# A change to a kernel

A Trainium2 kernel in Tile. Each change is traced through the code before it is run; then its result is given, and at the end why.

## The inputs

From the reference program:

~~~python
D_MODEL = 1024
BATCH = 1
SEQ = 1024
DEPTH = 1
DEC_BATCH = 8
DEC_SEQ = 4
PAST_LEN = 8192
PAGE_SIZE = 128
D_MIX = 2 * D_MODEL
S5_WIDTH = D_MIX // 4
S5_GROUP = 16
S5_GROUPS = S5_WIDTH // S5_GROUP
S5_STATE = 64
SSD_WIDTH = D_MIX - S5_WIDTH
SSD_HEAD_DIM = 64
SSD_HEADS = SSD_WIDTH // SSD_HEAD_DIM
SSD_GROUPS = 4
SSD_STATE = 128
SSD_CONV = 4
SSD_CHUNK = 128
SSD_XBC = SSD_WIDTH + 2 * SSD_GROUPS * SSD_STATE
IN_WIDTH = S5_WIDTH + SSD_WIDTH + SSD_XBC + SSD_HEADS
D_FF = ((8 * D_MODEL // 3 + 255) // 256) * 256
EPS = 1e-6
kernel_name = "hymba_s5_ssd_macaron_step"
_first_inputs = setup_inputs
_narrow_inputs = setup_inputs
~~~

The reference program's inputs, by name, type and shape:

~~~text
x_prompt: float32 [1, 1024, 1024]
x_sample: float32 [8, 4, 1024]
state_s5_re: float32 [1, 8, 32, 64]
state_s5_im: float32 [1, 8, 32, 64]
state_ssd: float32 [1, 8, 24, 64, 128]
state_conv: float32 [1, 8, 3, 2560]
ffn1_norm: float32 [1, 1024]
ffn1_w_gate: float32 [1, 1024, 2816]
ffn1_w_up: float32 [1, 1024, 2816]
ffn1_w_down: float32 [1, 2816, 1024]
mix_norm: float32 [1, 1024]
w_in: float32 [1, 1024, 4632]
s5_lambda_re: float32 [1, 32, 64]
s5_lambda_im: float32 [1, 32, 64]
s5_log_step: float32 [1, 32]
s5_b_re: float32 [1, 32, 64, 16]
s5_b_im: float32 [1, 32, 64, 16]
s5_c_re: float32 [1, 32, 16, 64]
s5_c_im: float32 [1, 32, 16, 64]
s5_d: float32 [1, 32, 16]
s5_w_glu: float32 [1, 512, 512]
s5_b_glu: float32 [1, 512]
ssd_conv_w: float32 [1, 4, 2560]
ssd_conv_b: float32 [1, 2560]
ssd_dt_bias: float32 [1, 24]
ssd_a_log: float32 [1, 24]
ssd_d: float32 [1, 24]
ssd_norm: float32 [1, 1536]
w_out: float32 [1, 2048, 1024]
ffn2_norm: float32 [1, 1024]
ffn2_w_gate: float32 [1, 1024, 2816]
ffn2_w_up: float32 [1, 1024, 2816]
ffn2_w_down: float32 [1, 2816, 1024]
final_norm: float32 [1024]
~~~

## The kernel

This version passes the check below. Parts that the changes do not touch are left out, as marked.

~~~python
from collections import deque
from contextlib import ExitStack
import numpy as np
import concourse.bass as bass
import concourse.tile as tile
from concourse import mybir
F32 = mybir.dt.float32
F32R = mybir.dt.float32r
I32 = mybir.dt.int32
AF = mybir.ActivationFunctionType
ALU = mybir.AluOpType
PSUM = bass.MemoryType.PSUM
DRAM = bass.MemoryType.DRAM
T = 1056
TP = 1024
BW = 352
BLOCKS = [(0, BW), (BW, BW), (2 * BW, BW)]
KD = 8
NH = 22
G4 = 4
NG5 = 32
NPAIR = 16
EPS = 1e-6
RND = 12582912.0
ADD, SUB, MUL = ALU.add, ALU.subtract, ALU.mult
class Slots:
    def __init__(self, pool, n, shape, dt, name):
        self.free = [pool.tile(shape, dt, name=f"{name}{i}") for i in range(n)]
    def get(self):
        return self.free.pop(0)
    def put(self, *t):
        self.free.extend(t)
class Build:
    def __init__(self, tc, a, o):
        self.tc, self.nc, self.a, self.o = tc, tc.nc, a, o
        self.bg = [deque(), deque()]
        self.since = [0, 0]
    def tt(self, out, x, y, op, eng=None):
        (eng or self.nc.vector).tensor_tensor(out, x, y, op=op)
    def ts(self, out, x, s1, op0, s2=None, op1=None, eng=None):
        e = eng or self.nc.vector
        if s2 is None:
            e.tensor_scalar(out, x, s1, None, op0=op0)
        else:
            e.tensor_scalar(out, x, s1, s2, op0=op0, op1=op1)
    def stt(self, out, x, s, y, op0, op1):
        self.nc.vector.scalar_tensor_tensor(out, x, s, y, op0=op0, op1=op1)
    def act(self, out, x, f, **k):
        self.nc.scalar.activation(out, x, f, **k)
    def cmul(self, outr, outi, ar, ai, br, bi, t1, t2):
        self.tt(t1, ai, bi, MUL)
        self.tt(t2, ar, br, MUL)
        self.tt(outr, t2, t1, SUB)
        self.tt(t1, ar, bi, MUL)
        self.tt(t2, ai, br, MUL)
        self.tt(outi, t1, t2, ADD)
    def later(self, gap, fn, q=0):
        self.bg[q].append((gap, fn))
    def tick(self):
        for q in range(2):
            self.since[q] += 1
            while self.bg[q] and self.since[q] >= self.bg[q][0][0]:
                _, fn = self.bg[q].popleft()
                self.since[q] = 0
                fn()
    def flush(self, q=0):
        while self.bg[q]:
            self.bg[q].popleft()[1]()
        self.since[q] = 0
    def bank(self):
        t = self.ring.popleft()
        self.ring.append(t)
        return t
    def abank(self):
        t = self.aring.popleft()
        self.aring.append(t)
        return t
# ... lines 78 to 99 left out
    def w_next(self):
        i = self.wi
        self.wi += 1
        self.w_pump()
        return i, self.wt[i]
    def w_done(self, i):
        self.wsp_free.put(*self.wt.pop(i))
    def dense(self, w, base, rhs, evac, kmajor=False, blocks=BLOCKS, M=128, step=None):
        nc = self.nc
        wh, wl = w
        K = len(rhs)
        step = M if step is None else step
        ps = {}
        def unit(k, b):
            c0, n = blocks[b]
            if k == 0:
                ps[b] = self.bank()
            p = ps[b][0:M, 0:n]
            kc = slice(base + k * step, base + k * step + M)
            xh, xl = rhs[k][0][:, c0:c0 + n], rhs[k][1][:, c0:c0 + n]
            nc.tensor.matmul(p, wh[:, kc], xh, start=(k == 0), stop=False)
            nc.tensor.matmul(p, wh[:, kc], xl, start=False, stop=False)
            nc.tensor.matmul(p, wl[:, kc], xh, start=False, stop=(k == K - 1))
            if k == K - 1:
                evac(b, c0, n, p)
            self.tick()
        if kmajor:
            for k in range(K):
                for b in range(len(blocks)):
                    unit(k, b)
        else:
            for b in range(len(blocks)):
                for k in range(K):
                    unit(k, b)
    def norm_tile(self, k, wcol, sq):
        x = self.x[k]
        hi, lo = self.xn[k]
        w = wcol[:, k:k + 1]
        self.act(hi, x, AF.Copy, scale=w)
        self.stt(lo, x, w, hi.bitcast(F32), MUL, SUB)
        if k == 0:
            self.act(self.acc, x, AF.Square)
        else:
            self.act(sq, x, AF.Square)
            self.tt(self.acc, self.acc, sq, ADD, self.nc.gpsimd)
    def rs_col(self, sums, n, y):
        nc = self.nc
        ps = self.abank()
        for c in range(9):
            m = min(128, T - c * 128)
            nc.tensor.matmul(ps[0:m, c:c + 1], sums[:, c * 128:c * 128 + m], self.ones[:, 0:1], start=True, stop=True)
        v, t = self.rv, self.rt
        nc.vector.memset(v, 1.0)
        self.ts(v[:, 0:8], ps[:, 0:8], 1.0 / n, MUL, EPS, ADD)
        self.ts(v[0:32, 8:9], ps[0:32, 8:9], 1.0 / n, MUL, EPS, ADD)
        self.act(t, v, AF.Sqrt)
        nc.vector.reciprocal(y, t)
        for _ in range(2):
            self.tt(t, y, y, MUL)
            self.tt(t, t, v, MUL)
            self.ts(t, t, -0.5, MUL, 1.5, ADD)
            self.tt(y, y, t, MUL)
    def rs_row(self, y, d):
        nc = self.nc
        ps = self.abank()
        nc.tensor.transpose(ps[0:9, 0:128], y, self.ident)
        nc.vector.tensor_copy(self.rr, ps[0:9, 0:128])
        nc.sync.dma_start(d, self.rr)
    def rs_load(self, d, dst):
        row = d.rearrange("a b -> (a b)")[0:T].rearrange("(o t) -> o t", o=1)
        self.nc.sync.dma_start(dst, row.broadcast_to([128, T]))
    def rs_steps(self, n, y, d, dst, gap0=14):
        self.later(gap0, lambda: self.rs_col(self.acc, n, y))
        self.later(3, lambda: self.rs_row(y, d))
        if dst is not None:
            self.later(0, lambda: self.rs_load(d, dst))
    def ffn(self, first, fin=None, last=None):
        nc = self.nc
        H = {}
        def gate_up(h):
            G = self.G
            i, w = self.w_next()
            def ev_gate(b, c0, n, p):
                c = slice(c0, c0 + n)
                g = self.tmp()
                self.tt(g[:, 0:n], p, self.rs[:, c], MUL)
                self.act(G[:, c], g[:, 0:n], AF.Silu)
                self.tt(G[:, c], G[:, c], self.rs[:, c], MUL, nc.gpsimd)
# ... lines 188 to 191 left out
            def ev_up(b, c0, n, p):
                c = slice(c0, c0 + n)
                g = self.tmp()
                self.tt(g[:, 0:n], p, G[:, c], MUL)
                self.act(hh[:, c], g[:, 0:n], AF.Copy)
                self.tt(hl[:, c], g[:, 0:n], hh[:, c].bitcast(F32), SUB)
# ... lines 198 to 206 left out
                    def ev(b, c0, n, p, m=m):
                        x = self.x[m][:, c0:c0 + n]
                        self.stt(x, p, 0.5, x, MUL, ADD)
# ... lines 210 to 224 left out
        else:
            down([NH - 2, NH - 1])
    def tmp(self):
        t = self.tb.popleft()
        self.tb.append(t)
        return t
    def ffn_pool(self, st):
        P = st.enter_context(self.tc.tile_pool(name="ffn", bufs=1))
        self.H = Slots(P, 6, [128, T], F32R, "h")
        self.G = P.tile([128, T], F32, name="G")
        self.sq = P.tile([128, T], F32, name="sq")
        return P
    def build(self):
        tc, nc, a, o = self.tc, self.nc, self.a, self.o
        with ExitStack() as st:
            st.enter_context(tc.manual_schedule())
            P = st.enter_context(tc.tile_pool(name="all", bufs=1))
            self.D = st.enter_context(tc.tile_pool(name="dram", bufs=1, space=DRAM))
            pp = st.enter_context(tc.tile_pool(name="pp", bufs=1, space=PSUM))
            banks = [pp.tile([128, 512], F32, name=f"b{i}") for i in range(8)]
            self.ring, self.aring = deque(banks[0:6]), deque(banks[6:8])
            self.banks = banks
            xn = Slots(P, 16, [128, T], F32R, "xn")
            self.xn = [(xn.get(), xn.get()) for _ in range(KD)]
            self.x = [P.tile([128, T], F32, name=f"x{k}") for k in range(KD)]
            self.rs = P.tile([128, T], F32, name="rs")
            self.acc = P.tile([128, T], F32, name="acc")
            self.wraw_free = Slots(P, 2, [128, 1024], F32, "wr")
            self.wsp_free = Slots(P, 6, [128, 1024], F32R, "ws")
            self.tb = deque([P.tile([128, 384], F32, name=f"tb{i}") for i in range(4)])
            self.ident = P.tile([128, 128], F32, name="ident")
            self.ones = P.tile([128, 128], F32, name="ones")
            self.nrm = P.tile([128, 4, 8], F32, name="nrm")
            self.rv, self.rt = P.tile([128, 9], F32, name="rv"), P.tile([128, 9], F32, name="rt")
            self.ry, self.rr = P.tile([128, 9], F32, name="ry"), P.tile([9, 128], F32, name="rr")
            self.rsd = [self.D.tile([9, 128], F32, name=f"rsd{i}") for i in range(7)]
            self.r8, self.a4 = P.tile([128, NPAIR], F32, name="r8"), P.tile([128, 2, NPAIR], F32, name="a4")
            self.wseq, self.wd, self.wp, self.wi, self.wraw, self.wt = self.weights(), 0, 0, 0, {}, {}
            nc.scalar.dma_start(self.nrm, a["nrm"])
            for k in range(KD):
                nc.scalar.dma_start(self.x[k], a["x"][:, k, :])
            nc.vector.memset(self.ones, 1.0)
            nc.gpsimd.affine_select(self.ident, self.ones, pattern=[[-1, 128]], compare_op=ALU.is_equal, fill=0.0,
                                    base=0, channel_multiplier=1)
            with ExitStack() as ph:
                F = self.ffn_pool(ph)
                self.w_pump()
                for k in range(KD):
                    self.norm_tile(k, self.nrm[:, 0], self.sq)
                self.rs_steps(1024, self.ry, self.rsd[0], self.rs)
                self.ffn(lambda: self.s5_prep(F), lambda m: self.norm_tile(m, self.nrm[:, 1], self.sq))
                self.flush()
            self.mixer()
            with ExitStack() as ph:
                self.ffn_pool(ph)
                self.rs_steps(1024, self.ry, self.rsd[6], self.rs)
                self.ffn(None, None, self.final)
    def final(self, rhs):
# ... lines 283 to 285 left out
        def finish(b):
# ... lines 287 to 289 left out
            nc.tensor.matmul(ps[:, 0:n], self.ones, self.acc[:, c], start=True, stop=True)
            v, y, t = self.acc[:, c], self.rs[:, c], self.tmp()[:, 0:n]
            self.ts(v, ps[:, 0:n], 1.0 / 1024, MUL, EPS, ADD)
            self.act(y, v, AF.Abs_reciprocal_sqrt)
# ... lines 294 to 298 left out
            for m in range(KD):
                x = self.x[m][:, c]
                self.tt(x, x, y, MUL, nc.gpsimd if m % 3 == 2 else nc.vector)
                nc.sync.dma_start(self.o["y"][:, m, c], x)
        for b in range(3):
# ... lines 304 to 306 left out
                def ev(_, c0, n, p, m=m):
                    x = self.x[m][:, c]
                    self.stt(x, p, 0.5, x, MUL, ADD)
                    t = self.acc[:, c] if m == 0 else self.tmp()[:, 0:n]
                    self.act(t, x, AF.Square)
                    if m:
                        self.tt(self.acc[:, c], self.acc[:, c], t, ADD, nc.gpsimd)
                    self.act(x, x, AF.Copy, scale=self.nrm[:, 3, m:m + 1])
# ... lines 315 to 323 left out
        def ffn(f):
            gu, dn = a["gu" + f], a["dn" + f]
            s = []
            for n in range(NH // 2):
                s += [gu[2 * n, 0], gu[2 * n, 1]]
                if n:
                    s += [dn[n - 1, 0], dn[n - 1, 1]]
                s += [gu[2 * n + 1, 0], gu[2 * n + 1, 1]]
            return s + [dn[NH // 2 - 1, 0], dn[NH // 2 - 1, 1]]
# ... lines 333 to 339 left out
    def s5_prep(self, F):
        nc, a, D = self.nc, self.a, self.D
        L = self.later
        f = lambda name, *s, dt=F32: F.tile([128, *s], dt, name=name)
# ... lines 344 to 346 left out
        dsk = F.tile([16, NG5], F32, name="dsk")
# ... lines 348 to 354 left out
        kt = F.tile([16, 4, 240], F32, name="kt")
        kd = F.tile([16, 4, 16], F32, name="kd")
        e8 = f("e8", 2, NPAIR)
        tab = f("tab", 2, 2, 128)
        self.dV = D.tile([128, NPAIR, 2, 128], F32, name="dV")
        self.dW = D.tile([128, NPAIR, 2, 128], F32, name="dW")
        self.dT = D.tile([128, NG5, 128], F32, name="dT")
        self.dTab = D.tile([128, NPAIR, 2, 128], F32, name="dTab")
        tt, ts, stt = self.tt, self.ts, self.stt
        V = {}
        def new():
            return tiny.popleft()
        def free(*t):
            tiny.extend(t)
# ... lines 369 to 383 left out
        self.i32 = f("i32", 16, dt=I32)
        def load():
            nc.sync.dma_start(par, a["s5p"])
            nc.sync.dma_start(dsk, a["s5d"])
            nc.gpsimd.memset(kt, 0.0)
        def mag():
            V["step"] = new()
            exp_(V["step"], lst)
            x, V["mag"] = new(), new()
            tt(x, lre, V["step"], MUL)
            exp_(V["mag"], x)
            free(x)
# ... lines 396 to 471 left out
        def coef():
# ... lines 473 to 489 left out
            R, I = (t[:, :, None].broadcast_to(sh) for t in (fr, fi))
# ... lines 491 to 508 left out
        def kern(sl):
# ... lines 510 to 520 left out
            sh = [16, 4, 16]
            tt(kd, self.ident[0:16, None, 0:16].broadcast_to(sh), dsk[:, 4 * sl:4 * sl + 4, None].broadcast_to(sh), MUL)
            tt(kt[:, :, 112:128], kt[:, :, 112:128], kd, ADD)
            for s in range(8):
                nc.sync.dma_start(self.dT[16 * s:16 * s + 16, 4 * sl:4 * sl + 4], kt[:, :, 16 * s:16 * s + 128])
        def doubleus(sl):
            s2 = slice(2 * sl, 2 * sl + 2)
            sh = [128, 2, 8, 16]
            v = lambda t: t[:, s2, None, :].broadcast_to(sh)
            aR, aI = (t[:, s2, 0:8, None].broadcast_to(sh) for t in (pwr, pwi))
            q = lambda t: t[:, 0:256].rearrange("p (g n h) -> p g n h", g=2, n=8)
            self.cmul(wr, wi, v(bbr), v(bbi), aR, aI, q(t1), q(t2))
        def turn(sl):
            ps = self.abank()
            for i in range(2):
                for j, t in enumerate((wr, wi)):
                    nc.tensor.transpose(ps[:, (2 * i + j) * 128:(2 * i + j + 1) * 128],
                                        t[:, i].rearrange("p n h -> p (n h)"), self.ident)
            self.act(we.rearrange("p i j c -> p (i j c)"), ps, AF.Copy)
            nc.sync.dma_start(self.dW[:, 2 * sl:2 * sl + 2], we)
        def table(sl, part):
# ... lines 542 to 546 left out
            for n in ((1, 2, 4, 8, 16), (32, 64))[part]:
                sh = [128, 2, n]
                u1, u2 = (t[:, 0:2 * n].rearrange("p (g n) -> p g n", n=n) for t in (t1, t2))
                bR, bI = (t[:, :, n - 1:n].broadcast_to(sh) for t in (c, s))
                self.cmul(c[:, :, n:2 * n], s[:, :, n:2 * n], c[:, :, 0:n], s[:, :, 0:n], bR, bI, u1, u2)
            if part == 1:
                u1, u2 = (t[:, 0:256].rearrange("p (g n) -> p g n", g=2) for t in (t1, t2))
                self.unit(c, s, u1, u2)
                nc.sync.dma_start(self.dTab[:, s2], tab)
        L(6, load)
        for fn in (mag, angle, quadrant, powers, coef):
            L(16, fn)
# ... lines 559 to 561 left out
            for part in range(2):
                L(12, lambda sl=sl, part=part: table(sl, part))
    def unit(self, c, s, u1, u2):
        self.tt(u1, c, c, MUL)
        self.tt(u2, s, s, MUL)
        self.tt(u1, u1, u2, ADD)
        self.ts(u1, u1, -0.5, MUL, 1.5, ADD)
        self.tt(c, c, u1, MUL)
        self.tt(s, s, u1, MUL)
    def mixer(self):
        tc, nc, a, o, D = self.tc, self.nc, self.a, self.o, self.D
        L = self.later
        self.ring, self.aring = deque(self.banks[0:4]), deque(self.banks[4:8])
        self.dU = D.tile([128, NG5, 144], F32, name="dU")
        self.dY = D.tile([512, 8, 136], F32, name="dY")
        self.dC = D.tile([4, 5, 128, T], F32, name="dC")
        self.dZ = D.tile([4, 3, 128, T], F32, name="dZ")
        self.dO = D.tile([4, 3, 128, T], F32, name="dO")
        self.dA = D.tile([9, 24, 128], F32, name="dA")
        with ExitStack() as st:
            M = st.enter_context(tc.tile_pool(name="m1", bufs=1))
            f = lambda name, *s: M.tile([128, *s], F32, name=name)
            self.raw, self.cacc, self.csm = f("raw", 1152), f("cacc", 1083), f("csm", 32)
            cw, cb_ = f("cw", 20, 4), f("cb", 20)
            self.hist = deque(f(f"hist{i}", 8, 3) for i in range(2))
            self.cst = deque(f(f"cst{i}", 9, 3) for i in range(2))
            self.bglu, self.wn, self.dcol = f("bglu", 4), f("wn", 12), f("dcol", 12)
            self.dt, self.acum, self.dtd = f("dt", 9, 24), f("acum", 9, 24), f("dtd", 9, 24)
            self.cd, self.cds = f("cd", 8, 24), f("cds", 8, 24)
            self.cmask = f("cmask", 128)
            self.smask = M.tile([32, 32], F32, name="smask")
            self.bmask = M.tile([96, 8], F32, name="bmask")
            for t, n in ((cw, "cw"), (cb_, "cb"), (self.bglu, "bglu"), (self.wn, "wn"), (self.dcol, "dcol")):
                nc.sync.dma_start(t, a[n])
            nc.gpsimd.memset(self.raw, 0.0)
            def xbc(g, j):
                ti = 5 * g + j
                i, w = self.w_next()
                raw, ca = self.raw, self.cacc
                rb = raw[:, 1027:1083].rearrange("p (b q) -> p b q", q=7)
                hist, cst = self.hist[0], self.cst[0]
                self.hist.rotate(1)
                self.cst.rotate(1)
                nc.sync.dma_start(hist, a["hist"][:, ti])
                def ev(b, c0, n, p):
                    m = min(n, TP - c0)
                    self.tt(raw[:, 3 + c0:3 + c0 + m], p[:, 0:m], self.rs[:, c0:c0 + m], MUL)
                    if m < n:
                        v = lambda t: t.rearrange("p (b q) -> p b q", q=4)
                        self.tt(rb[:, :, 3:7], v(p[:, m:n]), v(self.rs[:, TP:T]), MUL)
                        nc.gpsimd.tensor_copy(rb[:, :, 0:3], hist)
                self.dense(w, 0, self.xn, ev)
                self.w_done(i)
                self.act(ca[:, 0:1080], raw[:, 0:1080], AF.Identity, scale=cw[:, ti, 0:1], bias=cb_[:, ti:ti + 1])
                def tap(k):
                    self.stt(ca[:, 0:1080], raw[:, k:1080 + k], cw[:, ti, k:k + 1], ca[:, 0:1080], MUL, ADD)
                def state():
                    nc.gpsimd.tensor_copy(cst[:, 0], raw[:, 1024:1027])
                    nc.gpsimd.tensor_copy(cst[:, 1:9], rb[:, :, 4:7])
                def out():
                    self.act(ca[:, 0:TP], ca[:, 0:TP], AF.Silu)
                    self.act(self.csm.rearrange("p (b l) -> p b l", l=4),
                             ca[:, 1027:1083].rearrange("p (b q) -> p b q", q=7)[:, :, 0:4], AF.Silu)
                    nc.scalar.dma_start(self.dC[g, j, :, 0:TP], ca[:, 0:TP])
                    nc.scalar.dma_start(self.dC[g, j, :, TP:T], self.csm)
                    nc.scalar.dma_start(o["conv"][:, ti], cst)
                L(1, lambda: (tap(1), state()), 1)
                L(2, lambda: tap(2), 1)
                L(2, lambda: tap(3), 1)
                L(2, out, 1)
            def zed(g, j):
                i, w = self.w_next()
                def ev(b, c0, n, p):
                    t = self.tmp()[:, 0:n]
                    self.tt(t, p, self.rs[:, c0:c0 + n], MUL)
                    self.act(t, t, AF.Silu)
                    nc.scalar.dma_start(self.dZ[g, j, :, c0:c0 + n], t)
                self.dense(w, 0, self.xn, ev)
                self.w_done(i)
            def group(g):
                for j in range(5):
                    xbc(g, j)
                if g == 3:
                    self.flush(1)
                    for j, t in enumerate((self.raw[:, 0:T], self.cacc[:, 0:T])):
                        nc.sync.dma_start(t, self.dO[0, j])
                for j in range(3):
                    zed(g, j)
            with ExitStack() as s5:
                S = s5.enter_context(tc.tile_pool(name="s5", bufs=1))
                us = self.raw.rearrange("p (s c) -> p s c", s=8)
                self.rs_steps(1024, self.ry, self.rsd[1], self.rs)
                for ft in range(4):
                    i, w = self.w_next()
                    def ev(b, c0, n, p):
                        m = min(n, TP - c0)
                        v = lambda t: t.rearrange("p (j s) -> p s j", s=8)
                        self.tt(us[:, :, 8 + c0 // 8:8 + (c0 + m) // 8], v(p[:, 0:m]), v(self.rs[:, c0:c0 + m]), MUL)
                        if m < n:
                            v = lambda t: t.rearrange("p (b l) -> p l b", l=4)
                            self.tt(us[:, 0:4, 0:8], v(p[:, m:n]), v(self.rs[:, TP:T]), MUL)
                            nc.gpsimd.tensor_copy(us[:, 4:8, 136:144], us[:, 0:4, 0:8])
                    self.dense(w, 0, self.xn, ev, kmajor=(ft == 0))
                    self.w_done(i)
                    for s in range(8):
                        d = self.dU[(7 - s) * 16:(8 - s) * 16, 8 * ft:8 * ft + 8].rearrange("h g c -> g h c")
                        nc.sync.dma_start(d, us[:, s])
                i, w = self.w_next()
                dtT = self.cacc
                def ev(b, c0, n, p):
                    nc.vector.tensor_copy(dtT[0:24, c0:c0 + n], p)
                self.dense(w, 0, self.xn, ev, M=24)
                self.w_done(i)
                nc.gpsimd.memset(self.raw[:, 0:3], 0.0)
                self.ssd_prep(S, dtT)
                self.s5_steps(S)
                group(0)
                self.flush()
            with ExitStack() as sd:
                S = sd.enter_context(tc.tile_pool(name="ssd", bufs=1))
                self.ssd_tiles(S)
                for g in range(1, 4):
                    self.ssd_steps(g - 1)
                    group(g)
                self.ssd_steps(3)
                for fn in self.tail:
                    L(8, fn)
                self.mix_out()
    def ssd_prep(self, S, dtT):
        nc, a, L = self.nc, self.a, self.later
        f = lambda name, *s: S.tile([128, *s], F32, name=name)
# ... lines 693 to 695 left out
        bsame = S.tile([32, 32], F32, name="bsame")
        trib = S.tile([32, 32], F32, name="trib")
        lam = S.tile([32, 8, 24], F32, name="lam")
        big = S.tile([24, T], F32, name="acT")
        fl = lambda t: t.rearrange("p c h -> p (c h)")
        dt, acum, dtd = self.dt, self.acum, self.dtd
        def first():
            nc.sync.dma_start(row, a["dtrow"].broadcast_to([128, 48]))
            ge, g = ALU.is_ge, nc.gpsimd
            g.affine_select(tri, self.ones, pattern=[[1, 128]], compare_op=ge, fill=0.0, base=0, channel_multiplier=-1)
            self.ts(self.cmask, tri, -1.0, ADD, 1e30, MUL)
# ... lines 707 to 714 left out
        def turn():
# ... lines 716 to 720 left out
            self.tt(x[:, 0:8], ps[:, 0:192].rearrange("p (c h) -> p c h", h=24),
                    self.ry[:, 0:8, None].broadcast_to([128, 8, 24]), MUL)
            self.ts(x[0:32, 8], ps[0:32, 192:216], self.ry[0:32, 8:9], MUL)
            self.tt(x, x, row[:, None, 0:24].broadcast_to([128, 9, 24]), ADD)
            self.stt(fl(t), fl(x), -1.0, fl(x), MUL, ALU.max)
            self.act(e, t, AF.Exp, scale=-1.0)
# ... lines 727 to 762 left out
        def rows():
            ps = [self.abank() for _ in range(3)]
            for c in range(9):
                m = 32 if c == 8 else 128
                nc.tensor.transpose(ps[c // 4][0:24, (c % 4) * 128:(c % 4) * 128 + m], acum[0:m, c], self.ident[0:m, 0:m])
            for q in range(3):
                n = 32 if q == 2 else 512
                self.act(big[0:24, 512 * q:512 * q + n], ps[q][0:24, 0:n], AF.Copy)
            nc.sync.dma_start(self.dA[0:8].rearrange("c h l -> h c l"), big[0:24, 0:TP].rearrange("p (c l) -> p c l", l=128))
            nc.sync.dma_start(self.dA[8, :, 0:32], big[0:24, TP:T])
        for gap, fn in ((3, first), (4, turn), (6, plus), (24, sums), (12, rows)):
            L(gap, fn)
    def s5_steps(self, S):
        nc, L, a, o = self.nc, self.later, self.a, self.o
        f = lambda name, *s: S.tile([128, *s], F32, name=name)
        u, w5 = ([f(f"{n}{i}", *s) for i in range(2)] for n, s in (("u5", (4, 144)), ("w5", (2, 2, 128))))
        t5, v5, tb = f("t5", 4, 128), f("v5", 2, 2, 128), f("tb5", 2, 2, 128)
# ... lines 780 to 788 left out
        def load_in(sl):
            q = sl % 2
            nc.sync.dma_start(w5[q], self.dW[:, 2 * sl:2 * sl + 2])
            nc.sync.dma_start(u[q], self.dU[:, 4 * sl:4 * sl + 4])
        def load_turn(sl):
            nc.sync.dma_start(tb, self.dTab[:, 2 * sl:2 * sl + 2])
        def load_out(sl):
            nc.sync.dma_start(t5, self.dT[:, 4 * sl:4 * sl + 4])
            nc.sync.dma_start(v5, self.dV[:, 2 * sl:2 * sl + 2])
# ... lines 798 to 833 left out
        def out(sl):
            q = sl % 2
            ps = [self.abank(), self.abank()]
            for i in range(2):
                for e in range(2):
                    p = ps[e][:, 136 * i:136 * i + 136]
                    r = slice(64 * e, 64 * e + 64)
                    nc.tensor.matmul(p, t5[:, 2 * i + e], u[q][:, 2 * i + e, 0:136], start=True, stop=False)
                    nc.tensor.matmul(p, v5[r, i, 0], Sr[r, i], start=False, stop=False)
                    nc.tensor.matmul(p, v5[r, i, 1], Si[r, i], start=False, stop=True)
            for e in range(2):
                self.act(ysb.rearrange("p (i e) c -> p i e c", e=2)[:, :, e], ps[e][:, 0:272].rearrange("p (i c) -> p i c", i=2),
                         AF.Copy)
            for i in range(4):
                h = 64 * sl + 16 * i
                nc.scalar.dma_start(self.dY[h:h + 16].rearrange("h t c -> t h c"), ysb[:, i])
            if sl + 1 < 8:
                load_out(sl + 1)
            if sl + 2 < 8:
                load_in(sl + 2)
        def start():
            nc.sync.dma_start(s0, a["s0"])
            nc.gpsimd.memset(coef, 0.0)
            nc.gpsimd.memset(Sr[:, :, 8:9], 0.0)
            nc.gpsimd.memset(Si[:, :, 8:9], 0.0)
            load_in(0)
            load_in(1)
            load_turn(0)
            load_out(0)
        def fin():
            nc.sync.dma_start(o["s5p"], sp)
            sh = [128, NPAIR, 8]
            t1, t2 = (t.rearrange("p g c -> p (g c)")[:, 0:128].rearrange("p (g b) -> p g b", b=8) for t in (p1, p2))
            ar, ai = (self.a4[:, j, :, None].broadcast_to(sh) for j in range(2))
            for j, (x, y, op) in enumerate(((s0[:, 0], s0[:, 1], SUB), (s0[:, 1], s0[:, 0], ADD))):
                self.tt(t1, x, ar, MUL)
                self.tt(t2, y, ai, MUL)
                self.tt(t1, t1, t2, op)
                self.tt(sw[:, j], sw[:, j], t1, ADD)
            nc.sync.dma_start(o["s5s"], sw)
# ... lines 874 to 877 left out
            if sl:
                L(6, lambda sl=sl: out(sl - 1))
            if sl < 8:
                L(6, lambda sl=sl: rot(sl))
        L(2, fin)
    def ssd_tiles(self, S):
        f = lambda name, *s: S.tile([128, *s], F32, name=name)
        self.abc = f("abc", 6, 128)
        self.xb = deque(f(f"xb{i}", 5, 128) for i in range(3))
        self.zg = deque(f(f"zg{i}", 3, 128) for i in range(2))
        self.prod = deque((f(f"dec{i}", 6, 128), f(f"ce{i}", 6, 128), f(f"xd{i}", 384), f(f"xds{i}", 384), f(f"bt{i}", 128))
                          for i in range(2))
        self.hT, self.yf = f("hT", 384), f("yf", 3, 128)
        self.h0 = deque(f(f"h0{i}", 384) for i in range(3))
        self.ces, self.ys, self.xs, self.zs = f("ces", 6, 32), f("ys", 3, 32), f("xsm", 3, 32), f("zsm", 3, 32)
        self.bst = S.tile([96, 128], F32R, name="bst")
        self.bm = [S.tile([96, 128], F32R, name=f"bm{i}") for i in range(2)]
        self.xst = S.tile([96, 384], F32R, name="xst")
        self.tail = []
    def ssd_steps(self, g):
        nc, L, o = self.nc, self.later, self.o
        h6 = slice(6 * g, 6 * g + 6)
        cur = {}
        v6 = lambda t: t[:, 0:384].rearrange("p (r q) -> p r q", q=64)
        def load(c):
            n = 32 if c == 8 else 128
            cs = slice(128 * c, 128 * c + n)
            x = self.xb[0]
            self.xb.rotate(-1)
            nc.sync.dma_start(x[:, :, 0:n], self.dC[g, :, :, cs].rearrange("j p c -> p j c"))
            nc.sync.dma_start(self.abc[:, :, 0:n], self.dA[c:c + 1, h6, 0:n].broadcast_to([128, 6, n]))
            cur[c] = (x,)
        def load_z(c):
            n = 32 if c == 8 else 128
            z = self.zs if c == 8 else self.zg[0]
            if c < 8:
                self.zg.rotate(1)
            nc.sync.dma_start(z, self.dZ[g, :, :, 128 * c:128 * c + n].rearrange("j p c -> p j c"))
            cur["z", c] = z
        def stage_a(c):
            n = 32 if c == 8 else 128
            ab, xb = self.abc, cur[c][0]
            dec, ce, xd, xds, bt = prod = self.prod[0]
            self.prod.rotate(1)
            cur[c] += (prod,)
            Bm, Cm = xb[:, 0, 0:n], xb[:, 1, 0:n]
            mask = self.cmask if n == 128 else self.smask
            dec = dec[0:n, :, 0:n]
            for r in range(6):
                self.stt(dec[:, r], ab[0:n, r, 0:n], self.acum[0:n, c, 6 * g + r:6 * g + r + 1], mask, SUB, ALU.min)
            self.act(dec, dec, AF.Exp)
            ce = ce[:, :, 0:n] if n == 128 else self.ces
            self.act(ce, ab[:, :, 0:n], AF.Exp)
            p1, p2 = self.abank(), self.abank()
            nc.tensor.matmul(p2[0:n, 128:128 + n], Bm, Cm, start=True, stop=True)
            nc.tensor.transpose(p2[0:n, 0:128], Bm, self.ident)
            for j in range(3):
                nc.tensor.transpose(p1[0:n, 128 * j:128 * j + 128], xb[:, 2 + j, 0:n], self.ident)
            sh = [n, 6, 64]
            self.tt(v6(xd[0:n]), v6(p1[0:n]), self.dt[0:n, c, h6, None].broadcast_to(sh), MUL)
            self.tt(v6(xds[0:n]), v6(p1[0:n]), self.dtd[0:n, c, h6, None].broadcast_to(sh), MUL)
            self.tt(dec, dec, p2[0:n, None, 128:128 + n].broadcast_to([n, 6, n]), MUL)
            self.act(bt[0:n], p2[0:n, 0:128], AF.Copy)
            self.tt(ce, ce, xb[:, 1:2, 0:n].broadcast_to([128, 6, n]), MUL, nc.gpsimd)
            if c == 8:
                B, X = self.bst, self.xst
                b, x = bt[0:32], xds[0:32]
                self.act(B[0:32], b, AF.Copy)
                self.act(B[32:64], b, AF.Copy)
                self.tt(B[64:96], b, B[0:32].bitcast(F32), SUB)
                self.act(X[0:32], x, AF.Copy)
                self.act(X[64:96], x, AF.Copy)
                self.tt(X[32:64], x, X[0:32].bitcast(F32), SUB)
                nc.gpsimd.tensor_copy(self.xs, xb[:, 2:5, 0:n])
        def y_done(c, n, x, z, p3, s):
            cs = slice(128 * c, 128 * c + n)
            y = self.yf[:, :, 0:n]
            for j in range(3):
                self.stt(y[:, j], x[:, j], self.dcol[:, 3 * g + j:3 * g + j + 1], p3[:, j], MUL, ADD)
            self.tt(y, y, z, MUL)
            self.act(s, y, AF.Square)
            nc.scalar.dma_start(self.dO[g, :, :, cs].rearrange("j p c -> p j c"), y)
            self.tt(s[:, 0], s[:, 0], s[:, 1], ADD, nc.gpsimd)
            self.tt(self.acc[:, cs], s[:, 0], s[:, 2], ADD, nc.gpsimd)
        def stage_b(c):
            xb, (dec, ce, xd, xds, bt) = cur.pop(c)
            z = cur.pop(("z", c))
            p3, p4 = self.abank(), self.abank()
            for j in range(3):
                for off in range(2 if c else 1):
                    for e in range(2):
                        out = p3[64 * e:64 * e + 64, 128 * j:128 * j + 128]
                        r = 2 * j + e
                        lhs, rhs = ((xd, dec), (self.hT, ce))[off]
                        nc.tensor.matmul(out, lhs[:, 64 * r:64 * r + 64], rhs[:, r], start=(off == 0), stop=(off == 1 or c == 0))
            nc.tensor.matmul(p4[:, 0:384], bt, xds, start=True, stop=True)
            if c == 0:
                nc.vector.tensor_copy(self.hT, p4[:, 0:384])
            else:
                self.tt(v6(self.hT), v6(self.hT), self.cd[:, c, h6, None].broadcast_to([128, 6, 64]), MUL, nc.gpsimd)
                self.tt(self.hT, self.hT, p4[:, 0:384], ADD)
            y_done(c, 128, xb[:, 2:5], z, p3[:, 0:384].rearrange("p (j c) -> p j c", j=3), dec[:, 0:3])
            if c == 7:
                nc.sync.dma_start(o["ssdp"][g], self.hT)
        def sample_load(b):
            h0 = self.h0[0]
            self.h0.rotate(-1)
            nc.sync.dma_start(h0, self.a["h0"][g, :, b])
            cur["h", b] = h0
        def sample_b():
            _, (dec, ce, xd, xds, bt) = cur.pop(8)
            p3 = self.abank()
            for r in range(6):
                out = p3[64 * (r % 2):64 * (r % 2) + 64, 32 * (r // 2):32 * (r // 2) + 32]
                nc.tensor.matmul(out, xd[0:32, 64 * r:64 * r + 64], dec[0:32, r, 0:32], start=True, stop=True)
            nc.vector.tensor_copy(self.ys, p3[:, 0:96].rearrange("p (j c) -> p j c", j=3))
        def sample_m(b):
            self.ts(self.bm[b % 2], self.bst.bitcast(F32), self.bmask[:, b:b + 1], MUL)
        def sample_out(b):
            nc.scalar.dma_start(o["ssds"][g, :, b], cur.pop(("h", b)))
        def sample_h(b):
# ... lines 999 to 1001 left out
            if b + 2 < 8:
                sample_load(b + 2)
            for r in range(6):
                out = p[64 * (r % 2):64 * (r % 2) + 64, 384 + 4 * (r // 2):388 + 4 * (r // 2)]
                nc.tensor.matmul(out, h0[:, 64 * r:64 * r + 64], self.ces[:, r, 4 * b:4 * b + 4], start=True, stop=True)
            nc.tensor.matmul(p[:, 0:384], bm, self.xst, start=True, stop=True)
            self.tt(v6(h0), v6(h0), self.cds[:, b, h6, None].broadcast_to([128, 6, 64]), MUL, nc.gpsimd)
            y = self.ys[:, :, 4 * b:4 * b + 4]
            self.tt(y, y, p[:, 384:396].rearrange("p (j c) -> p j c", j=3), ADD)
            self.tt(h0, h0, p[:, 0:384], ADD)
            if b < 7:
                sample_m(b + 1)
        def sample_done():
            sample_out(7)
            y_done(8, 32, self.xs, self.zs, self.ys, self.xs)
        tail, self.tail = self.tail, [
            lambda: stage_b(7),
            lambda: self.rs_col(self.acc, 384, self.ry),
            lambda: self.rs_row(self.ry, self.rsd[2 + g]),
        ]
        L(1, lambda: (load(8), load_z(8)))
        for i in range(9):
            c = (i + 8) % 9
            L(6 if i else 12, lambda c=c: stage_a(c))
            if c != 7:
                L(0, lambda c=c: load((c + 1) % 9))
            if i == 0:
                for n, fn in enumerate(tail):
                    L(10 if n else 6, fn)
                L(0, lambda: (load_z(0), sample_load(0), sample_load(1), sample_m(0)))
            else:
                L(7, sample_b if i == 1 else lambda c=c: stage_b(c - 1))
                if c < 7:
                    L(0, lambda c=c: load_z(c + 1))
                L(6, lambda b=i - 1: sample_h(b))
        L(6, sample_done)
    def mix_out(self):
        nc = self.nc
        L = lambda gap, fn: self.later(gap, fn, 1)
        stage = [self.raw[:, 0:T], self.cacc[:, 0:T]]
        blocks = [(0, 384), (384, 384), (768, 288)]
        xn = self.xn
        R = {0: xn[0:3], "v": xn[3:7], "o5": [xn[7], *xn[0:3]], 1: xn[3:6], 2: xn[0:3], 3: xn[5:8]}
        def fetch(g, j, t):
            nc.sync.dma_start(t, self.dO[g, j])
        def split(g, j, t):
            hi, lo = R[g][j]
            w = self.wn[:, 3 * g + j:3 * g + j + 1]
            if g:
                self.tt(t, t, self.rs, MUL, nc.gpsimd)
            self.act(hi, t, AF.Copy, scale=w)
            self.stt(lo, t, w, hi.bitcast(F32), MUL, SUB)
        def load_steps(g, gap):
            L(gap, lambda: (self.rs_load(self.rsd[2 + g], self.rs), fetch(g, 0, stage[0]), fetch(g, 1, stage[1])))
            L(gap, lambda: (split(g, 0, stage[0]), fetch(g, 2, stage[0])))
            L(gap, lambda: split(g, 1, stage[1]))
            L(gap, lambda: split(g, 2, stage[0]))
        def vfetch(k, t):
            y = self.dY[128 * k:128 * k + 128]
            nc.sync.dma_start(t[:, 0:TP].rearrange("p (s c) -> p s c", s=8), y[:, :, 8:136])
            nc.sync.dma_start(t[:, TP:T].rearrange("p (s c) -> p s c", s=4), y[:, 0:4, 0:8])
        def vsplit(k, t):
            hi, lo = R["v"][k]
            self.act(t, t, AF.Gelu_apprx_tanh)
            self.act(hi, t, AF.Copy)
            self.tt(lo, t, hi.bitcast(F32), SUB)
        def glu():
            V, O5 = R["v"], R["o5"]
            for q in range(2):
                i, w = self.w_next()
                for mm in range(2):
                    m = 2 * q + mm
                    def ev(b, c0, n, p, m=m):
                        s, v = self.tmp(), self.tmp()
                        self.act(s[:, 0:n], p, AF.Sigmoid, bias=self.bglu[:, m:m + 1])
                        vh, vl = V[m]
                        self.tt(v[:, 0:n], vh[:, c0:c0 + n].bitcast(F32), vl[:, c0:c0 + n].bitcast(F32), ADD)
                        self.tt(s[:, 0:n], s[:, 0:n], v[:, 0:n], MUL)
                        e = min(n, TP - c0)
                        parts = [(s[:, 0:e].rearrange("p (s j) -> p s j", j=128),
                                  lambda t: t[:, 0:TP].rearrange("p (j s) -> p s j", s=8)[:, c0 // 128:(c0 + e) // 128])]
                        if e < n:
                            parts.append((s[:, e:n].rearrange("p (l b) -> p l b", b=8),
                                          lambda t: t[:, TP:T].rearrange("p (b l) -> p l b", l=4)))
                        hi, lo = O5[m]
                        for x, view in parts:
                            self.act(view(hi), x, AF.Copy)
                            self.tt(view(lo), x, view(hi).bitcast(F32), SUB)
                    self.dense(w, mm * 512, V, ev, blocks=blocks)
                self.w_done(i)
        def project(rhs, done=None, kmajor=False, scaled=False):
            K = len(rhs)
            for q in range(4):
                i, w = self.w_next()
                for mm in range(2):
                    m = 2 * q + mm
                    def ev(b, c0, n, p, m=m):
                        x = self.x[m][:, c0:c0 + n]
                        if scaled:
                            t = self.tmp()[:, 0:n]
                            self.tt(t, p, self.rs[:, c0:c0 + n], MUL)
                            self.tt(x, x, t, ADD, nc.gpsimd)
                        else:
                            self.tt(x, x, p, ADD)
                    self.dense(w, mm * K * 128, rhs, ev, kmajor=kmajor and m == 0)
                    if done:
                        done(m)
                self.w_done(i)
        split(0, 0, stage[0])
        self.rs_load(self.rsd[2], self.rs)
        fetch(0, 2, stage[0])
        split(0, 1, stage[1])
        split(0, 2, stage[0])
        for k in range(4):
            L(3 if k < 2 else 8, lambda k=k: vfetch(k, stage[k % 2]))
            if k:
                L(6, lambda k=k: vsplit(k - 1, stage[(k - 1) % 2]))
        L(8, lambda: vsplit(3, stage[1]))
        project(R[0], kmajor=True, scaled=True)
        self.flush(1)
        glu()
        load_steps(1, 12)
        project(R["o5"], kmajor=True)
        self.flush(1)
        load_steps(2, 12)
        project(R[1])
        self.flush(1)
        self.flush(0)
        load_steps(3, 12)
        project(R[2])
        self.flush(1)
        def done(m):
            if m < 5:
                self.norm_tile(m, self.nrm[:, 2], self.raw[:, 0:T])
        project(R[3], done)
        for m in range(5, 8):
            self.norm_tile(m, self.nrm[:, 2], self.raw[:, 0:T])
def _tiles(w, k):
    K, N = w.shape
    return w.reshape(k, 128, N // 128, 128).transpose(2, 1, 0, 3).reshape(N // 128, 128, K)
def _group(w, k, m):
    return w.reshape(k, 128, 8 // m, m, 128).transpose(2, 1, 3, 0, 4).reshape(8 // m, 128, m * k * 128)
def _cols(v):
    return v.reshape(-1, 128).T
# ... lines 1146 to 1189 left out
_OUTS = {"y": [128, 8, T], "s5p": [128, 2, 16], "s5s": [128, 2, 16, 8], "ssdp": [4, 128, 384], "ssds": [4, 128, 8, 384],
         "conv": [128, 20, 9, 3]}
def _unpack(r, ch):
    y = r["y"].transpose(1, 0, 2).reshape(1024, T).T
    unpair = lambda v: v.reshape(2, 64, 16, *v.shape[2:]).transpose(2, 0, 1, *range(3, v.ndim + 1)).reshape(32, 64, *v.shape[2:])
    p = [unpair(r["s5p"][:, j])[None, None] for j in range(2)]
    s = [unpair(r["s5s"][:, j]).transpose(2, 0, 1)[None] for j in range(2)]
    hp = r["ssdp"].transpose(0, 2, 1).reshape(1, 1, 24, 64, 128)
    hs = r["ssds"].transpose(2, 0, 3, 1).reshape(1, 8, 24, 64, 128)
    cp, cs = np.empty((3, 2560), np.float32), np.empty((8, 3, 2560), np.float32)
    cp[:, ch] = r["conv"][:, :, 0].transpose(2, 1, 0).reshape(3, 2560)
    cs[:, :, ch] = r["conv"][:, :, 1:].transpose(2, 3, 1, 0).reshape(8, 3, 2560)
    got = (y[0:1024].reshape(1, 1024, 1024), y[1024:].reshape(8, 4, 1024), *p, hp, cp[None, None], *s, hs, cs[None])
    return tuple(np.ascontiguousarray(g) for g in got)
def _trace(nc, arrays):
    ins = {k[3:]: nc.dram_tensor(k, v.shape, mybir.dt.from_np(v.dtype), kind="ExternalInput").ap() for k, v in arrays.items()}
    outs = {k: nc.dram_tensor("out_" + k, s, F32, kind="ExternalOutput").ap() for k, s in _OUTS.items()}
    with tile.TileContext(nc) as tc:
        Build(tc, ins, outs).build()
def kernel(**inputs):
    import concourse.bacc as bacc
    from concourse.bass_utils import run_bass_kernel_spmd
    arrays, ch = _pack(inputs)
    nc = bacc.Bacc("TRN2", target_bir_lowering=False, num_devices=1)
    _trace(nc, arrays)
    r = run_bass_kernel_spmd(nc, [arrays], core_ids=[0])
    return _unpack({k: r.results[0]["out_" + k] for k in _OUTS}, ch)
~~~

## The check

Each version is built for the chip and then run in the instruction-level simulator with its race detector on. The run must end, and the outputs must be finite and agree with the reference within bounds. A version can fail by a data race, a semaphore race, a deadlock, NaN or inf, wrong values, a read of memory that it has not written, or a refusal by the build. The simulator fills memory that was never written with NaN and refuses most reads of bytes that still belong to an earlier tile. Tile gives a tile its slot at its first write; tiles of one tag take their slots in the order in which the code first writes them, while other ready work may be reordered; a deadlock over slots is found when the kernel is built. The race detector takes semaphore waits and drains, with what follows from them, as order. Queue order serves between TensorE's matmuls and transposes, except in the row-tile case below; on another engine it does not order a compute instruction's write after an earlier compute instruction's read, whatever the distance. It also counts as data races, when nothing orders them, two engines on one PSUM bank and 32-partition quadrant, reads included; two matmuls from different row tiles of one tiling mode into one bank and quadrant; and two Pool instructions in which different Q7 cores both read or both write the same 16 partitions, the cores being counted from each operand's start partition. A wait on an engine's compute instruction covers its earlier compute instructions. Most reads of SBUF or PSUM bytes last written under another tensor's name are refused, padding included.

## Change 1, to the kernel above

~~~diff
--- before.py
+++ after.py
@@ -251,7 +251,7 @@
             self.acc = P.tile([128, T], F32, name="acc")
             self.wraw_free = Slots(P, 2, [128, 1024], F32, "wr")
             self.wsp_free = Slots(P, 6, [128, 1024], F32R, "ws")
-            self.tb = deque([P.tile([128, 384], F32, name=f"tb{i}") for i in range(4)])
+            self.tb = deque([P.tile([128, 384], F32, name=f"tb{i}") for i in range(3)])
             self.ident = P.tile([128, 128], F32, name="ident")
             self.ones = P.tile([128, 128], F32, name="ones")
             self.nrm = P.tile([128, 4, 8], F32, name="nrm")
@@ -571,7 +571,7 @@
     def mixer(self):
         tc, nc, a, o, D = self.tc, self.nc, self.a, self.o, self.D
         L = self.later
-        self.ring, self.aring = deque(self.banks[0:4]), deque(self.banks[4:8])
+        self.ring, self.aring = deque(self.banks[0:3]), deque(self.banks[3:8])
         self.dU = D.tile([128, NG5, 144], F32, name="dU")
         self.dY = D.tile([512, 8, 136], F32, name="dY")
         self.dC = D.tile([4, 5, 128, T], F32, name="dC")
@@ -610,6 +610,7 @@
                         v = lambda t: t.rearrange("p (b q) -> p b q", q=4)
                         self.tt(rb[:, :, 3:7], v(p[:, m:n]), v(self.rs[:, TP:T]), MUL)
                         nc.gpsimd.tensor_copy(rb[:, :, 0:3], hist)
+                        nc.gpsimd.memset(raw[:, 0:3], 0.0)
                 self.dense(w, 0, self.xn, ev)
                 self.w_done(i)
                 self.act(ca[:, 0:1080], raw[:, 0:1080], AF.Identity, scale=cw[:, ti, 0:1], bias=cb_[:, ti:ti + 1])
@@ -631,20 +632,18 @@
                 L(2, out, 1)
             def zed(g, j):
                 i, w = self.w_next()
+                t = (self.raw, self.cacc)[j % 2][:, 0:T]
                 def ev(b, c0, n, p):
-                    t = self.tmp()[:, 0:n]
-                    self.tt(t, p, self.rs[:, c0:c0 + n], MUL)
+                    self.tt(t[:, c0:c0 + n], p, self.rs[:, c0:c0 + n], MUL)
+                def out():
                     self.act(t, t, AF.Silu)
-                    nc.scalar.dma_start(self.dZ[g, j, :, c0:c0 + n], t)
+                    nc.scalar.dma_start(self.dZ[g, j], t)
                 self.dense(w, 0, self.xn, ev)
                 self.w_done(i)
+                L(2, out, 1)
             def group(g):
                 for j in range(5):
                     xbc(g, j)
-                if g == 3:
-                    self.flush(1)
-                    for j, t in enumerate((self.raw[:, 0:T], self.cacc[:, 0:T])):
-                        nc.sync.dma_start(t, self.dO[0, j])
                 for j in range(3):
                     zed(g, j)
             with ExitStack() as s5:
@@ -672,7 +671,6 @@
                     nc.vector.tensor_copy(dtT[0:24, c0:c0 + n], p)
                 self.dense(w, 0, self.xn, ev, M=24)
                 self.w_done(i)
-                nc.gpsimd.memset(self.raw[:, 0:3], 0.0)
                 self.ssd_prep(S, dtT)
                 self.s5_steps(S)
                 group(0)
@@ -887,7 +885,7 @@
         self.zg = deque(f(f"zg{i}", 3, 128) for i in range(2))
         self.prod = deque((f(f"dec{i}", 6, 128), f(f"ce{i}", 6, 128), f(f"xd{i}", 384), f(f"xds{i}", 384), f(f"bt{i}", 128))
                           for i in range(2))
-        self.hT, self.yf = f("hT", 384), f("yf", 3, 128)
+        self.hT, self.hS, self.yf = f("hT", 384), f("hS", 384), f("yf", 3, 128)
         self.h0 = deque(f(f"h0{i}", 384) for i in range(3))
         self.ces, self.ys, self.xs, self.zs = f("ces", 6, 32), f("ys", 3, 32), f("xsm", 3, 32), f("zsm", 3, 32)
         self.bst = S.tile([96, 128], F32R, name="bst")
@@ -974,8 +972,9 @@
             if c == 0:
                 nc.vector.tensor_copy(self.hT, p4[:, 0:384])
             else:
-                self.tt(v6(self.hT), v6(self.hT), self.cd[:, c, h6, None].broadcast_to([128, 6, 64]), MUL, nc.gpsimd)
-                self.tt(self.hT, self.hT, p4[:, 0:384], ADD)
+                self.tt(self.hT, self.hS, p4[:, 0:384], ADD)
+            if c < 7:
+                self.tt(v6(self.hS), v6(self.hT), self.cd[:, c + 1, h6, None].broadcast_to([128, 6, 64]), MUL, nc.gpsimd)
             y_done(c, 128, xb[:, 2:5], z, p3[:, 0:384].rearrange("p (j c) -> p j c", j=3), dec[:, 0:3])
             if c == 7:
                 nc.sync.dma_start(o["ssdp"][g], self.hT)
@@ -1107,11 +1106,14 @@
                     if done:
                         done(m)
                 self.w_done(i)
-        split(0, 0, stage[0])
+        self.flush(1)
         self.rs_load(self.rsd[2], self.rs)
-        fetch(0, 2, stage[0])
-        split(0, 1, stage[1])
-        split(0, 2, stage[0])
+        fetch(0, 0, stage[1])
+        fetch(0, 1, stage[0])
+        split(0, 0, stage[1])
+        fetch(0, 2, stage[1])
+        split(0, 1, stage[0])
+        split(0, 2, stage[1])
         for k in range(4):
             L(3 if k < 2 else 8, lambda k=k: vfetch(k, stage[k % 2]))
             if k:
~~~

### Trace

1. The diff, in order:
   - `self.tb` goes from 4 to 3 tiles of [128,384] F32, which is 1536 B less per partition.
   - In `mixer`, `ring` becomes banks 0..2 and `aring` becomes banks 3..7.
   - `xbc.ev` gains a Pool memset of `raw[:, 0:3]`.
   - `zed` evacuates into `raw` or `cacc` (`j % 2`). Silu and the store to `dZ[g, j]` become a step `L(2, out, 1)`.
   - `group` loses the prefetch of `dO[0, 0..1]` and its `flush(1)` at g == 3.
   - The one-time memset of `raw[:, 0:3]` goes.
   - `hS` [128,384] is added, 1536 B.
   - `stage_b` splits the state update between `hS` and `hT`.
   - `mix_out` starts with `flush(1)`, and its stage buffers swap for group 0.

2. Temporaries: does any code hold more than 3 at once? `glu.ev` holds `s` and `v`, two of them. `zed` now holds none, and the printed users elsewhere hold one. Some lines of `final` and `gate_up` are left out. The printed users fit in 3.

3. Banks: `dense` with `kmajor=True` opens `ps[0..2]`, so it needs three banks at once, and the ring holds exactly 3. A block-major run opens one at a time. In `aring`, `rows` takes 3 and `stage_a` and `stage_b` take 2 each, against 5. The two rings share no bank. Reuse across calls is a dependency between named tiles. No conflict arises here.

4. Zero prefix: `raw[:, 0:3]` is now overwritten by `zed` (columns 0..1055) and must be zero before the taps. In `xbc.ev` the last block has c0=704, n=352, m=320, so `m < n` holds once per call and the memset is issued. The readers (`self.act(ca[:, 0:1080], raw[:, 0:1080]...)`, `tap`) are issued after the dense. Columns 3..1026 come from the three blocks and 1027..1082 from `rb` (3:7 on Vector, 0:3 on Pool). All of 0..1082 is rewritten in each call. Pool memset into SBUF is legal, and both Pool writes start at partition 0, so each core keeps its own partitions.

5. Does `zed(g, 0)` overwrite `raw` before the taps of `xbc(g, 4)`? A dense has 8 × 3 = 24 units, each ending in `tick`. The queue-1 steps have gaps 1, 2, 2, 2, so they run at ticks 1, 3, 5, 7. The first `ev` is in unit 8, before tick 8. `tap(3)` and the conv `out` are therefore issued before the write into `raw`. `cacc` is first written in unit 8 of `zed(g, 1)`, later still.

6. The steps of `zed` against one another: after `zed(g, 0)` the step `out` waits in queue 1. `since[1]` is already 17, so it runs at tick 1 of `zed(g, 1)`, before `zed(g, 2)` rewrites `raw` in its unit 8. The closure's `t`, `g` and `j` belong to its own call. Likewise `out` of `zed(g, 1)` runs at tick 1 of `zed(g, 2)`. Buffer reuse is in order.

7. When is `dZ[g, 2]` stored, and who reads it first? `zed(0, 2)` ends with `L(2, out, 1)` after its last tick, so the step is still queued when `group(0)` returns. Next comes `self.flush()`, whose default is `q=0`. It empties `self.bg[0]` and sets `since[0] = 0`, but queue 1 is untouched. The `s5` pool closes, `ssd_tiles` creates tiles, and `ssd_steps(0)` puts `L(1, lambda: (load(8), load_z(8)))` at the head of empty queue 0.

8. `group(1)` then calls `xbc(1, 0)`, and its dense reaches the first `tick`. The loop is `for q in range(2)`, so queue 0 goes first: `since[0]` becomes 1, the gap is 1, and `load(8)` and `load_z(8)` are issued. `load_z(8)` runs `nc.sync.dma_start(z, self.dZ[g, :, :, 128 * c:128 * c + n]...)` with g=0, c=8, n=32. That reads `dZ[0, 0..2, :, 1024:1056]`. Only afterwards does q=1 run `out` of `zed(0, 2)`, which writes `dZ[0, 2]`.

9. Could an earlier line have written `dZ[0, 2]`? The only printed writer is `nc.scalar.dma_start(self.dZ[g, j], t)` with j=2, and the old store in `ev` is gone. Could any tick fall between `zed(0, 2)` and `load_z(8)`? `tick` is called from `dense.unit`, and no dense is printed in between; the printed flushed steps call none. `dZ[0, 0]` and `dZ[0, 1]` were stored, but plane 2 was not. The dependency between the two DMAs follows code order, read first and write second, so the later store waits for the load instead of feeding it. There is no race, but the read meets 128 × 32 words never written.

10. Consequence: `self.zs[:, 2]` receives the unwritten fill. `sample_done` calls `y_done(8, 32, self.xs, self.zs, ...)`, which multiplies y by it and stores to `dO[0]`. If the read were let through, NaN would reach the sample rows of y. The same happens at g=1: the steps of `ssd_steps(0)` have gaps 1 + 12 + 8·19 + 6 = 171, below the 192 ticks of a group. Queue 0 is empty again, so `load_z(8)` for g=1 also precedes `out` of `zed(1, 2)`.

11. State update: at c=0, `hT` = p4 and `hS` = hT·cd[1]. At c=1 the matmul reads the undecayed `hT`, then `hT = hS + p4`. At c=3, `hS` holds hT·cd[3], made at c=2. At c=7, `hT = hS + p4` and no `hS` is made, so the index `c + 1` stops at 7 of 0..7. The values equal the old ones, `hS` is written before its first read, and all Pool operands are in SBUF. Its 1536 B match the `tb` tile given up.

12. `mix_out`: `flush(1)` issues `out` of `zed(3, 2)` before `fetch(0, 1, stage[0])` overwrites `raw`, and `cacc` was stored earlier. Stage 1 holds plane 0 and stage 0 plane 1; `split(0, 0, stage[1])` comes before `fetch(0, 2, stage[1])`. Each split meets its own plane. `rs_load` follows the last `zed` read of `rs`. This part holds.

13. Weighing: the banks, temporaries, zero prefix, state split and stage swap hold on the printed lines. The deferred store does not: `load_z(8)` of group 0 is placed before the only write of `dZ[0, 2]` on every schedule, because the code order itself is reversed. The forecast is a read of never-written DRAM, with NaN in the output as the alternative face of the same fault.

Verdict before the run: it reads memory that it has not written, or goes out of bounds (chance of passing: 4 in 100).

### Result

The version produced NaN or inf.

~~~text
NonfiniteError: dZ_6790 has 4096 nan elements, 33.33333333333333%
~~~

## Trying a fix

Steps 7 to 9 found it: the 4096 NaN elements are 128 × 32 words, 33.33% of the three `dZ` planes that `load_z(8)` reads. The third plane's `out` must be issued before the next `tick`; `self.flush(1)` at the end of `group` does so for every g.

~~~diff
--- before.py
+++ after.py
@@ -647,4 +647,5 @@
                 for j in range(3):
                     zed(g, j)
+                self.flush(1)
             with ExitStack() as s5:
                 S = s5.enter_context(tc.tile_pool(name="s5", bufs=1))
~~~

When `group` returns, all three planes of `dZ[g]` have been written in code order, so `load_z(8)` waits for its stores at every g. The flush finds only the `out` of `zed(g, 2)`, the earlier steps having run. It adds no tile or bank, and the flush in `mix_out` then finds queue 1 empty. A fault that the NaN hid, in the narrower rings, the stage swap or left-out lines, remains the main risk. Chance of passing: 90 in 100.

The patched version passed the check.

The run confirms that the patched version passes the check; it was not run on a chip. The patch cures the fault. The deferral of plane 2's Silu and store past the next dense's first unit is given up. "must be issued before the next `tick`" is too strong: moving `load_z(8)` to a step after that `out` would also mend the order. At g = 2 and 3 this fault does not need the flush.

## Why change 1 failed

Tile records dependencies in the order in which the code issues the accesses, so a write issued later cannot feed an earlier read. The NaN fill is the check's stated rule. Before the change these lines were protected by storing each block inside `ev`, during the dense.

A chip would be harmed too: `load_z(8)` would fetch whatever HBM held, and `y_done` would multiply sample rows by it.

The trace in hindsight. The forecast was right on the cause, and steps 7 to 9 decided it. Recounted: gaps 1 + 12 + 8·19 + 6 = 171 against 8 × 24 = 192 ticks for `ssd_steps(0)`; conv steps at ticks 1, 3, 5, 7, leaving 17. From `ssd_steps(1)` on, the tail adds 6 + 10 + 10, which makes 197. So `load_z(8)` for g = 2 comes at tick 6 of `group(3)`, after `out` of `zed(2, 2)` at tick 1, and g = 3 has the `flush(1)` of `mix_out`. The order was reversed at g = 0 and 1.

Step 13 expected a read of never-written DRAM and kept NaN as the other face; the message shows NaN at the `dZ` read itself. The pass of the patched version supports steps 3, 4, 5, 6, 11 and 12 within the check. Step 2 rested partly on left-out lines of `final` and `gate_up`. No second fault was named.

To carry over. When a store moves from inline code into a deferred queue, trace the last item of each phase: which flush or tick issues it, and whether any reader, in inline code or on another queue, is issued ahead of it. Here that reader was on the queue that is served first at the same tick.
